# A change to a kernel

A Trainium2 kernel in raw Bass. Each change is traced through the code before it is run; then its result is given, and at the end why.

## The inputs

From the reference program:

~~~python
D_MODEL = 1024
BATCH = 1
SEQ = 256
DEPTH = 1
HEAD_DIM = 64
ATTN_GROUPS = ((128, 1), (512, 4), (2048, 16))
N_GROUPS = len(ATTN_GROUPS)
ATTN_HEADS_PER_GROUP = 4
ATTN_GROUP_WIDTH = ATTN_HEADS_PER_GROUP * HEAD_DIM
Q_BLOCK = 128
ROPE_THETA = 10000.0
RWKV_HEADS = 8
RWKV_WIDTH = RWKV_HEADS * HEAD_DIM
DECAY_LORA = 32
ICLR_LORA = 32
GATE_LORA = 96
RWKV_GN_EPS = 64e-5
D_FF = 4 * D_MODEL
PLE_DIM = 256
NORM_EPS = 1e-6
ATTN_QKV_COLS = 3 * N_GROUPS * ATTN_GROUP_WIDTH
RWKV_SPLITS = (RWKV_WIDTH, 2 * RWKV_WIDTH, 3 * RWKV_WIDTH,
               3 * RWKV_WIDTH + DECAY_LORA, 3 * RWKV_WIDTH + DECAY_LORA + ICLR_LORA)
RWKV_COLS = 3 * RWKV_WIDTH + DECAY_LORA + ICLR_LORA + GATE_LORA
GATE_COLS = 2 * D_MODEL
IN_COLS = ATTN_QKV_COLS + RWKV_COLS + GATE_COLS
SB_HEADS = 4
DSA_HEADS = 4
NSA_HEADS = 4
BRANCH_WIDTH = 4 * HEAD_DIM
IDX_HEADS = 4
IDX_DIM = 64
DSA_TOPK = 256
CMP_LEN = 32
CMP_STRIDE = 16
CMP_HIDDEN = 128
SEL_LEN = 64
SEL_TOPN = 16
WINDOW = 512
def setup_inputs(seed=0):
    out = dict(first_inputs(seed))
    for name, value in second_inputs(seed + 1).items():
        if name != "x":
            out[name + "_2"] = value
    return out
def setup_inputs(seed=0):
    import zlib
    import numpy as np
    out = dict(_drawn_inputs(seed))
    spreads = {}
    factors = {'rwkv_k_k': 6.16,
     'rwkv_k_a': 3.393,
     'rwkv_ln_w': 3.925,
     'rwkv_ln_b': 4.059,
     'mix_post_norm': 3.843,
     'ffn_pre_norm': 4.05,
     'ffn_post_norm': 4.598,
     'ple_post_norm': 4.829,
     'norm_mix_2': 3.307,
     'cmp_pos_k_2': 8.0,
     'cmp_w1_k_2': 3.588,
     'cmp_w2_k_2': 3.198,
     'cmp_pos_v_2': 6.583,
     'norm_mem_q_2': 8.0,
     'norm_mem_kv_2': 8.0,
     'norm_ffn_2': 2.813}
    for name, (base, spread) in spreads.items():
        noise = np.random.default_rng([zlib.crc32(name.encode()), seed]).standard_normal(out[name].shape)
        drawn = base * np.exp(spread * noise) if base else spread * noise
        out[name] = __import__('jax').numpy.asarray(drawn.astype(out[name].dtype))
    for name, factor in factors.items():
        out[name] = (out[name] * factor).astype(out[name].dtype)
    return out
~~~

## The kernel

This version passes the check below. Parts that the changes do not touch are left out, as marked.

~~~python
from contextlib import ExitStack
import itertools
import math
import numpy as np
import concourse.bass as bass
from concourse import mybir
F32 = mybir.dt.float32
F32R = mybir.dt.float32r
I32 = mybir.dt.int32
ALU = mybir.AluOpType
ACT = mybir.ActivationFunctionType
AX = mybir.AxisListType.X
# ... lines 13 to 97 left out
    def up(self, *name, by=1):
        self.n += by
        assert self.value.setdefault(name, self.n) == self.n, (self.handle, name)
        return self.handle
    def land(self, *name):
        return self.up(*name, by=16)
    def at(self, *name):
        assert self.value[name] if Count.known else True, name
        return self, self.value.get(name, 0)
Count.known = False
class Waits:
    def __init__(self, e):
        self.e, self.past = e, {}
    def wait_ge(self, count, value):
        if self.past.get(count, 0) < value:
            self.past[count] = value
            self.e.wait_ge(count.handle, value)
class Blank:
    def then_inc(self, sem, by=1):
        return self
    def wait_ge(self, sem, value):
        return self
# ... lines 120 to 135 left out
    def alone(self, g):
        while self.go("alone", g):
            pass
# ... lines 139 to 141 left out
    def beside(self, main, side, lag):
        more = self.go("side", side)
        n = 0
        while self.go("main", main):
            n += 1
            if n > lag and more:
                more = self.go("side", side)
        while more:
            more = self.go("side", side)
# ... lines 151 to 206 left out
def program(nc, A, consts, vecs, pt, out):
    with ExitStack() as ctx:
        Count.known = False
        counts = []
        def count(name):
            counts.append(Count(ctx.enter_context(nc.semaphore(name))))
            return counts[-1]
        PSUM = ctx.enter_context(nc.psum_tensor("psum", [128, 8, 512], F32))
# ... lines 215 to 258 left out
        def half_of(x, i, n):
            return x[:, i, 512 * n:512 * n + 512]
# ... lines 261 to 311 left out
        mt = view3(P + 11776, 2, 1024)
        tm = [view(P + 8704 + 512 * i, 512) for i in range(4)]
# ... lines 314 to 350 left out
        for i, (o_rel, o_acc, o_e, o_et) in enumerate(((P + 11264, P + 30760, P + 25128, P + 25640),
# ... lines 352 to 355 left out
        for i, (o_e, o_et, o_ec, o_etc) in enumerate(((P + 23080, P + 23592, P + 24616, P + 24104),
# ... lines 357 to 432 left out
        HEAD = {"ff": (2, plan_f), "in2": (2, plan_2), "fn": (1, plan_n)}
        DOWN = {"dn1": (A["w_ff_out"][0], hid1, 32, P + 3072, P + 19968), "dn2": (A["w_ffn_out_2"][0], hid2, 22, P + 3072, P + 17408)}
        WO = {"wo1": (A["w_out"][0], [P + 15360 + 2048 * n for n in range(4)], mHi, mLo),
# ... lines 436 to 442 stand in the diff
        x_in = [count("x_in0"), count("x_in1")]
        id_in, vec_in, const_in, lora_in, pt_in, xr_in, mem_in, cw2_in, out_done = [
            count(n) for n in ("id_in", "vec_in", "const_in", "lora_in", "pt_in", "xr_in", "mem_in", "cw2_in", "out_done")]
        w1_in = count("w1_in")
        gain_in = {k: count("gain_" + k) for k in ("ff", "pg", "in2", "fi")}
        slot_in = [count(f"slot_in{n}") for n in range(8)]
        ple_pe, ple_act = count("ple_pe"), count("ple_act")
        seam_pe, seam_act, seam_dve, seam_pool = [count("seam_" + n) for n in ("pe", "act", "dve", "pool")]
        head_pe = count("head_pe")
        z_act, z_dve, z_pool = count("z_act"), count("z_dve"), count("z_pool")
        split_act, split_dve = count("split_act"), count("split_dve")
        main_pe, main_act, main_dve, main_pool = [count("main_" + n) for n in ("pe", "act", "dve", "pool")]
# ... lines 455 to 461 stand in the diff
        dsa_pe, dsa_act, dsa_dve = [[count(f"dsa{i}_" + n) for i in range(2)] for n in ("pe", "act", "dve")]
        key_act, key_dve = count("key_act"), count("key_dve")
        cmp_pe, cmp_act, cmp_dve, cmp_pool = [count("cmp_" + n) for n in ("pe", "act", "dve", "pool")]
        nsa_pe, nsa_act, nsa_dve = [[count(f"nsa{i}_" + n) for i in range(2)] for n in ("pe", "act", "dve")]
        mem_pe, mem_act, mem_dve = [count("mem_" + n) for n in ("pe", "act", "dve")]
        init_dve, init_pool = count("init_dve"), count("init_pool")
# ... lines 468 to 476 left out
        def sync_program(e):
# ... lines 478 to 482 left out
            def load(name, n, pieces, *until):
                for event in tenant[n]:
                    q.wait_ge(*event)
                for j, piece in enumerate(pieces):
# ... lines 487 to 490 left out
            def stream(tag, turn):
                st = ST[tag]
                for j, (pieces, _) in enumerate(st.slots):
                    load((tag, j), turn[j % 3], [cols(*p) for p in pieces], main_pe.at(tag, j, 1))
            def head(tag, W, slots):
                for n, s in enumerate(slots):
                    load((tag, "head", n), s, [cols(W, c0, w, 0, 8, d0, 256) for c0, w, d0 in HEAD[tag][1][n][0]], head_pe.at(tag, n))
            def squares(tag, slots, n0=0):
                W = WO[tag][0]
                for n, s in enumerate(slots, n0):
                    load((tag, n), s, [cols(W, 512 * (n % 2), 512, 4 * (n // 2), 4, 0, 512)], wo_pe.at(tag, "y", 1, 1))
            def down(tag, ring, at):
                W, K = DOWN[tag][0], DOWN[tag][2]
                for n in range(K // 2):
                    load((tag, n), ring[(at + n) % 6], [cols(W, 0, 1024, 2 * n, 2, 0, 1024)], down_pe.at(tag, 1, 2 * n + 1))
            for n in range(2):
                _, src = cols(A["w_ple"][0], 512 * n, 512, 0, 2, 512 * n, 1024)(0)
                e.dma_start(w_ple[:, :, 512 * n:512 * n + 512], src).then_inc(ple_in[n].land("ple"), 16)
            stream("st1", (0, 2, 5))
            tenant[4], tenant[1], tenant[3] = [(main_pe.at("st1", j, 1),) for j in (22, 23, 23)]
# ... lines 511 to 528 stand in the diff
            tenant[6] = (seam_dve.at("in2", 1, "pt", 1), seam_act.at("in2", 1, "ps", 1))
            def up2(b, n):
                load((b, 0), n, [cols(A["w_up_2"][0, b], 0, 1024, 0, 2, 0, 1024)], up_pe.at(b, 1, 1))
            for j, (pieces, _) in enumerate(st.slots):
                load(("st2", j), (3, 0, 5)[j % 3], [cols(*p) for p in pieces], main_pe.at("st2", j, 1))
                if j == 1:
                    q.wait_ge(*wo_pe.at("pg", "y", 1, 1))
                    for h, name in enumerate(("cmp_w1_k_2", "cmp_w1_v_2")):
# ... lines 537 to 547 left out
            squares("wo2", (6,))
            q.wait_ge(*up_dve.at(1, 1, 1))
            e.dma_start(mem_sb, A["mem_2"][0].rearrange("(i p) d -> p i d", p=128)).then_inc(mem_in.land("mem"), 16)
            squares("wo2", (5, 1, 4), 1)
# ... lines 552 to 557 left out
            q.wait_ge(*wo_pe.at("wo2", "y", 1, 1))
            e.dma_start(gain["fi"], A["norm_final_2"].partition_broadcast(128)).then_inc(gain_in["fi"].land("gain"), 16)
            ring = (4, 2, 3, 0, 5, 1)
            head("fn", A["w_ffn_in_2"][0], ring[:1])
            for j, (pieces, _) in enumerate(ST["fn"].slots):
                load(("fn", j), ring[(1 + j) % 6], [cols(A["w_ffn_in_2"][0], *p[1:]) for p in pieces], main_pe.at("fn", j, 1))
            down("dn2", ring, 22)
# ... lines 565 to 567 left out
            e.dma_start(o_d[:, 1, 512:1024], half_of(XN, 1, 1)).then_inc(out_done.land(1, 1), 16)
            q.wait_ge(*out_done.at(1, 0))
        def tensor_program(e, turns):
            q = Waits(e)
            free = {b: () for b in range(8)}
            pa, pg = itertools.cycle((2, 3, 4)), itertools.cycle((0, 1))
# ... lines 574 to 595 left out
            def turn_parts(tag, i, x, made):
                for b in range(2):
                    q.wait_ge(*made(i, b))
                    n = turned_bank(tag, i, b)
                    p = bank(n)
                    for c in range(4):
                        t = tr(quarters(p)[:, c, :], x[:, i, 512 * b + 128 * c:512 * b + 128 * c + 128])
                    t.then_inc(wo_pe.up(tag, "t", i, b), 1)
                    free[n] = [wo_dve.at(tag, "tl", i, b)]
                    yield
            def seam(tag, i, at_once=False):
                yield
                if at_once:
                    for _ in turn(tag, i, XN):
                        pass
# ... lines 611 to 620 left out
            def head(tag, banks, freed, late):
                slots, plan = HEAD[tag]
                for i in range(2):
                    for n in range(slots):
# ... lines 625 to 629 left out
                        for j, m in enumerate(plan[n][1]):
# ... lines 631 to 645 left out
            def feature_chunk(st, j, b, widths, freed, late):
# ... lines 647 to 649 left out
                for h, m in enumerate(widths):
# ... lines 651 to 774 left out
            def down_first(tag):
                K = DOWN[tag][2]
# ... lines 777 to 780 left out
            def down_second(tag, read):
                K = DOWN[tag][2]
# ... lines 783 to 789 left out
            def down_columns(tag):
                K = DOWN[tag][2]
# ... lines 792 to 838 left out
            def rwkv():
# ... lines 840 to 1131 left out
                yield from strict()
                yield from turned()
                yield from chain()
# ... lines 1135 to 1141 stand in the diff
                for i in range(2):
                    for hh in range(2):
                        W = 128 * (i + 1)
# ... lines 1145 to 1187 left out
                        q.wait_ge(*main_act.at("v", 1, 1))
# ... lines 1189 to 1200 left out
            def up3(tag, K, ring):
                for i in range(2):
                    a = slice(128 * i, 128 * i + 128)
                    for n in range(2):
                        b = next(ring)
                        p = bank(b)
                        q.wait_ge(*up_dve.at(tag, "o", i if tag == "r" else 1))
                        for k in range(K):
                            q.wait_ge(*up_dve.at(tag, "w", k))
                            c = slice(512 * n, 512 * n + 512)
                            wh, wl = up_wh[tag][k][:, c], up_wl(tag, k)[:, c]
                            mm(p, up_oh[tag][:, k, a], wh, k == 0, False)
                            mm(p, up_oh[tag][:, k, a], wl, False, False)
                            t = mm(p, up_ol[tag][:, k, a], wh, False, k == K - 1)
# ... lines 1215 to 1221 stand in the diff
                for _ in range(4):
                    turns.go("up", ups)
# ... lines 1224 to 1234 stand in the diff
                n = HEAD[tag][0]
                for j in range(len(ST[tag].slots)):
                    if ST[tag].wide(j):
# ... lines 1238 to 1240 left out
            def seam_gate(i):
                yield
                yield from turn_parts("pg", i, H, lambda i, b: seam_dve.at("pg", i, "h", b))
# ... lines 1244 to 1253 left out
            def read2(n):
                return [main_act.at("qa", n) if n < 2 else rope_act.at("in2", n)]
            turns.beside(head("in2", (0, 2), read2, lambda n: rotate2(n - 1)), seam("in2", 1, True), 3)
            def main_b():
                for n in range(2, 7):
                    yield from feature_chunk(st2, n - 2, next(pg), plan_2[n][1], read2(n), lambda n=n: rotate2(n - 1))
# ... lines 1260 to 1266 stand in the diff
                    if r == 4:
                        yield from ups[0]
                        yield from ups[1]
            def stick():
                bs = [next(pa2) for _ in range(3)]
                p0, p1 = [bank(b) for b in bs[:2]], bank(bs[2])
                q.wait_ge(*main_act.at("qa", 1))
# ... lines 1274 to 1314 left out
                for i in range(2):
                    q.wait_ge(*main_act.at("vt2", i))
# ... lines 1317 to 1451 left out
            rows = turn_parts("wo2", 0, mt2, lambda i, b: up_dve.at(2, i, b))
# ... lines 1453 to 1458 left out
            def two_norms():
                rows = seam("mq", 0)
# ... lines 1461 to 1467 left out
            first_rows = block("wo2", 0, (0, 2))
# ... lines 1469 to 1561 left out
        def scalar_program(e, turns):
# ... lines 1563 to 1581 left out
            def turn_parts(tag, i):
                for b in range(2):
                    n = turned_bank(tag, i, b)
                    q.wait_ge(*wo_pe.at(tag, "t", i, b))
                    act(WO[tag][2][:, 4 * b:4 * b + 4, 128 * i:128 * i + 128], quarters(bank(n)), ACT.Identity,
                        scale=1.0 if tag == "pg" else 0.5).then_inc(wo_act.up(tag, "th", i, b), 1)
                    yield
# ... lines 1589 to 1627 left out
            def feature_chunk(st, j, widths, read):
                steps = 1 + len(widths)
# ... lines 1630 to 1648 left out
            def split_wo(tag, n, *events):
                whole, hi = slot(held(tag, n)), rview(WO[tag][1][n], 2048)
                q.wait_ge(*landed(tag, n))
                for event in events:
                    q.wait_ge(*event)
                for h in range(2):
                    c = slice(1024 * h, 1024 * h + 1024)
                    copy(hi[:, c], whole[:, c]).then_inc(wo_act.up(tag, "hi", n, h), 1)
# ... lines 1657 to 1715 left out
            def qkv():
# ... lines 1717 to 1719 left out
                def read_v(r, w):
                    return lambda i, p: copy(vtok[:, i, 512 * r:512 * r + w], p[:, 0:w]).then_inc(main_act.up("v", r, i), 1)
# ... lines 1722 to 1726 left out
            def gate(r):
                def read(i, p):
                    if r < 2:
                        q.wait_ge(*rw_pe.at("X21"))
                    act(gates_sb[:, i, 512 * r:512 * r + 512], p, ACT.Tanh, scale=0.5).then_inc(main_act.up("g1", r, i), 1)
# ... lines 1732 to 1876 left out
            def attention():
# ... lines 1878 to 1903 left out
                over = at_pe.at("o", 1, 1)
                up_rows("a", 0, 2, at_act.at("o", 1, 1))
                yield
                for k in range(2):
                    up_columns("a", k, over)
                    yield
                up_rows("r", 0, 1, over, rw_dve.at("o", 0))
                yield
                for k in range(2):
                    up_columns("r", k, over)
                    yield
            def up_columns(tag, k, over):
                q.wait_ge(*landed(tag, k // 2))
                q.wait_ge(*over)
                copy(up_wh[tag][k], slot(held(tag, k // 2))[:, 1024 * (k % 2):1024 * (k % 2) + 1024]).then_inc(up_act.up(tag, "w", k), 1)
            def up_rows(tag, i, n, *events):
# ... lines 1920 to 1922 left out
                copy(up_oh[tag][:, :, a], up_o[tag][:, :, a]).then_inc(up_act.up(tag, "o", i + n - 1), 1)
# ... lines 1924 to 1931 left out
            ups = up_a()
            over = [rw_dve.at("o", 1), rw_pe.at("yt", 1)]
            def rwkv_up():
                for n in range(4):
                    next(rw_bank)
                    if n == 0:
# ... lines 1938 to 1943 stand in the diff
                yield from turns.paired(gates(), attention())
                for _ in range(4):
                    turns.go("up", ups)
# ... lines 1947 to 1955 stand in the diff
            def seam(tag, i, banks):
                for n in range(2):
                    q.wait_ge(*wo_pe.at("wo1", "y", i, n))
# ... lines 1959 to 1962 left out
            first_rows = block()
            for _ in range(3):
                turns.go("wo", first_rows)
            turns.beside(first_rows, turn_parts("wo1", 1), 1)
            turns.beside(block(), seam("ff", 0, (0, 2)), 9)
            def relu2(n, b):
                if n >= 2:
                    q.wait_ge(*main_dve.at("ff", n - 2))
                act(rl[n % 2], halves(bank(b)), ACT.Relu).then_inc(main_act.up("ff", n), 1)
            def swiglu(n, b):
                if n >= 2:
                    q.wait_ge(*main_dve.at("fn", n - 2))
                act(sl[n % 2], bank(b)[:, 0:256], ACT.Sigmoid).then_inc(main_act.up("fn", n), 1)
            def low_sum(tag, n, b):
                if n >= HEAD[tag][0] + 3:
                    q.wait_ge(*main_dve.at(tag, n - 2, "x"))
                copy(rh[n % 2], PSUM[:, b:b + 2, 256:512]).then_inc(main_act.up(tag, n, "x"), 1)
            def swiglu_wide(n, b):
# ... lines 1981 to 1983 left out
                act(sl[n % 2], rl[n % 2][:, 0, :], ACT.Sigmoid).then_inc(main_act.up("fn", n), 1)
# ... lines 1985 to 2000 left out
            def seam_gate(i):
# ... lines 2002 to 2004 left out
                for n in ((0, 1, 2), (3,))[i]:
                    split_wo("pg", n)
                yield
                yield from turn_parts("pg", i)
# ... lines 2009 to 2013 left out
            def seam_ple(i, banks):
                for b in range(2):
                    q.wait_ge(*wo_pe.at("pg", "t", i, b))
                def gate(n):
                    q.wait_ge(*wo_pe.at("pg", "y", i, n))
                    act(half_of(XN, i, n), bank(banks[n]), ACT.Sigmoid).then_inc(seam_act.up("in2", i, "sg", n), 1)
                def gated(n):
                    q.wait_ge(*seam_dve.at("in2", i, "pe", n))
                    post_square("in2", i, n, half_of(pE, i, n))
# ... lines 2023 to 2035 left out
            def read2(n, b):
                if n < 2:
                    copy(QA[:, 2 * n:2 * n + 2, :], halves(bank(b))).then_inc(main_act.up("qa", n), 1)
# ... lines 2039 to 2042 left out
            def read_vt(i, p):
                copy(vt[:, i, 0:256], p[:, 0:256])
                act(g12[:, 12 * i:12 * i + 12], p[:, 448:460], ACT.Tanh, scale=0.5).then_inc(main_act.up("vt2", i), 1)
            def main_b():
                for n in range(2, 7):
                    b = next(pg)
                    yield from feature_chunk(st2, n - 2, plan_2[n][1], lambda: read2(n, b))
                    if n == 6:
                        q.wait_ge(*rope_pool.at("in2", 5))
                        for m, half in enumerate(half_rows[::-1]):
# ... lines 2053 to 2057 left out
            pa2 = itertools.cycle((2, 3, 4))
# ... lines 2059 to 2065 left out
            ups = [up_0(), up_steps(), up_steps()]
            def gate_parts(r, n):
# ... lines 2068 to 2073 left out
                if (r, n) == (5, 4):
                    split_wo("wo2", 0, stick_act.at("o"), up_pe.at(0, 1, 1))
                if (r, n) == (5, 6):
                    up_rows(2, 0, 2, up_pe.at(0, 1, 1), *attended(2))
            def gates_main():
                for r in range(6):
                    def read(i, p):
                        if r >= 2:
                            q.wait_ge(*cmp_pe.at("w1", 3, 1))
                        act(half_of(gate2[r // 2], i, r % 2), p, ACT.Tanh, scale=0.5).then_inc(main_act.up("g2", r, i), 1)
                    for n, _ in enumerate(token_range(st2, 7 + 2 * r, 2, read)):
                        gate_parts(r, n)
                        yield
                    if r == 4:
                        yield from ups[0]
                        yield from ups[1]
# ... lines 2090 to 2181 left out
            rows = turn_parts("wo2", 0)
# ... lines 2183 to 2193 left out
            first_rows = block()
# ... lines 2195 to 2201 left out
            def two_norms():
                rows = seam_add("mq", 0)
# ... lines 2204 to 2249 left out
            for n in range(2):
                q.wait_ge(*seam_dve.at("fi", 1, "add", n))
                act(rh[n], halves(half_of(H, 1, n)), ACT.Square, accum=norm_ss["fi", 1][:, n:n + 1]).then_inc(seam_act.up("fi", 1, "sq", n), 1)
            q.wait_ge(*seam_dve.at("fi", 1, "hg", 0))
            q.wait_ge(*seam_pool.at("fi", 1, "nr"))
            act(half_of(XN, 1, 0), half_of(XN, 1, 0), ACT.Identity, scale=norm_ss["fi", 1][:, 4:5]).then_inc(seam_act.up("fi", 1, "y"), 1)
            q.wait_ge(*seam_act.at("fi", 1, "y"))
            e.dma_start(o_d[:, 1, 0:512], half_of(XN, 1, 0)).then_inc(out_done.land(1, 0), 16)
        def vector_program(e, turns):
# ... lines 2259 to 2284 left out
            def gained(tag, i, n, y):
# ... lines 2286 to 2288 left out
                tt(half_of(XN, i, n), y, gain[tag][:, 512 * n:512 * n + 512], ALU.mult).then_inc(seam_dve.up(tag, i, "pt", n), 1)
            def post_norm(tag, i, rows, h, hsrc, between=nothing):
# ... lines 2291 to 2302 left out
                for n in range(2):
                    q.wait_ge(*seam_dve.at(tag, i, "pt", n))
                    stt(half_of(h, i, n), half_of(XN, i, n), rs, half_of(hsrc, i, n), ALU.mult, ALU.add).then_inc(seam_dve.up(tag, i, "h", n), 1)
# ... lines 2306 to 2316 left out
            def turn_parts(tag, i):
                a = slice(128 * i, 128 * i + 128)
                for b in range(2):
                    n = turned_bank(tag, i, b)
                    q.wait_ge(*wo_act.at(tag, "th", i, b))
                    stt(WO[tag][3][:, 4 * b:4 * b + 4, a], quarters(bank(n)), 1.0 if tag == "pg" else 0.5,
                        WO[tag][2][:, 4 * b:4 * b + 4, a].bitcast(F32), ALU.mult, ALU.subtract) \
                        .then_inc(wo_dve.up(tag, "tl", i, b), 1)
                    yield
# ... lines 2326 to 2381 left out
            def split_wo(tag, n, parts=(0, 1)):
                whole, hi, lo_ = slot(held(tag, n)), rview(WO[tag][1][n], 2048), rview(slot_at(held(tag, n)), 2048)
                for h in parts:
                    c = slice(1024 * h, 1024 * h + 1024)
                    q.wait_ge(*wo_act.at(tag, "hi", n, h))
                    tt(lo_[:, c], whole[:, c], hi[:, c].bitcast(F32), ALU.subtract).then_inc(wo_dve.up(tag, "lo", n, h), 1)
# ... lines 2388 to 2447 left out
            def rwkv():
# ... lines 2449 to 2555 left out
                def strict():
# ... lines 2557 to 2560 left out
                    for i in range(2):
                        for p in range(2):
# ... lines 2563 to 2565 left out
                            for n, (x, r) in enumerate(((XA4[i], lower), (XB4[i], upper))):
                                e.copy_predicated(x[r, :, p, :], rep(first_sub[r], 4).bitcast(I32), quarters(o[r, 256:512])) \
                                    .then_inc(rw_dve.up("xl", i, p, n), 1)
                    for i in range(2):
                        q.wait_ge(*rw_dve.at("ls", i, 1))
                        for g, (x, r, w) in enumerate(((XA[i], lower, upper), (XB[i], upper, lower))):
# ... lines 2572 to 2612 left out
                        e.tensor_copy(TL[i][lower], o[half_rows[1 - i]]).then_inc(rw_dve.up("S", i), 1)
# ... lines 2614 to 2647 left out
                yield from chain()
                yield from state(0)
                yield from turns.paired(second(), normed(0))
# ... lines 2651 to 2658 stand in the diff
                ma = const(C_MA, 768)
                yield
                yield
                for i in range(2):
                    for hh in range(2):
                        W, nb = 128 * (i + 1), 3 * (i + 1)
                        bs = [bank(next(pa)) for _ in range(i + 2)]
                        for par in range(2):
# ... lines 2667 to 2677 left out
                            for n, (ps, mask, dst) in enumerate(pieces):
# ... lines 2679 to 2709 left out
            def up_columns(tag, k):
                c = slice(1024 * (k % 2), 1024 * (k % 2) + 1024)
                q.wait_ge(*up_act.at(tag, "w", k))
                tt(up_wl(tag, k), slot(held(tag, k // 2))[:, c], up_wh[tag][k].bitcast(F32), ALU.subtract).then_inc(up_dve.up(tag, "w", k), 1)
            def up_rows(tag, i, n):
                a = slice(128 * i, 128 * (i + n))
# ... lines 2716 to 2726 stand in the diff
                    for n in range(2):
                        p = bank(next(ring))
                        q.wait_ge(*up_pe.at(tag, i, n))
                        for event in events:
                            q.wait_ge(*event)
                        read(i, n, p)
                        yield
            def read_a(i, n, p):
                stt(half_of(mt, i, n), half_of(gates_sb, i, n), 1.0, p, ALU.add, ALU.mult).then_inc(up_dve.up("a", i, n), 1)
# ... lines 2736 to 2744 stand in the diff
                yield from turns.paired(gates(), attention())
                for _ in range(4):
                    turns.go("up", ups)
# ... lines 2748 to 2756 stand in the diff
            def seam(tag, i):
                q.wait_ge(*xr_in.at("xr"))
                post_norm(tag, i, {n: bank((0, 2, 1, 3)[2 * i + n]) for n in range(i, 2)}, H, xr)
                norm(tag, i, H[:, i, :], XN[:, i, :])
# ... lines 2761 to 2766 left out
            first_rows = block()
            for _ in range(3):
                turns.go("wo", first_rows)
            turns.beside(first_rows, turn_parts("wo1", 1), 1)
            turns.beside(block(), seam("ff", 0), 9)
            def relu2(n, b):
                q.wait_ge(*main_act.at("ff", n))
                tt(hid1[:, 2 * n:2 * n + 2, :], halves(bank(b)), rl[n % 2], ALU.mult).then_inc(main_dve.up("ff", n), 1)
            def sums(tag, n, b):
                if n >= 2:
                    q.wait_ge(*main_dve.at(tag, n - 2))
                q.wait_ge(*main_act.at(tag, n, "x"))
# ... lines 2779 to 2783 left out
            def swiglu_wide(n, b):
                if n < 22:
                    sums("fn", n, b)
                if n - 1 > HEAD["fn"][0]:
                    m = n - 1
                    s, x = sl[m % 2], rl[m % 2]
                    q.wait_ge(*main_act.at("fn", m))
# ... lines 2791 to 2793 left out
            def swiglu(n, b):
                p, s = bank(b), sl[n % 2]
                q.wait_ge(*main_act.at("fn", n))
# ... lines 2797 to 2815 left out
            def seam_gate(i):
                rows = {n: bank((0, 2, 1, 3)[2 * i + n]) for n in range(2)}
                if i == 0:
                    post_norm("pg", 0, rows, H, H)
                    for n in range(3):
                        split_wo("pg", n)
                else:
                    post_norm("pg", 1, rows, H, H, lambda h: split_wo("pg", 3, () if h else (0, 1)))
                yield
                yield from turn_parts("pg", i)
# ... lines 2826 to 2829 left out
            def ple_gated(i, n):
                q.wait_ge(*seam_act.at("in2", i, "sg", n))
                tt(half_of(pE, i, n), half_of(pE, i, n), half_of(XN, i, n), ALU.mult).then_inc(seam_dve.up("in2", i, "pe", n), 1)
            def ple_gained(i, n):
                q.wait_ge(*seam_dve.at("in2", i, "pe", n))
                gained("in2", i, n, half_of(pE, i, n))
# ... lines 2836 to 2857 left out
            def read_vt(i, p):
                if i == 0:
                    q.wait_ge(*rope_pool.at("in2", 5))
                    for m, half in enumerate(half_rows):
# ... lines 2862 to 2864 left out
                q.wait_ge(*main_act.at("vt2", i))
# ... lines 2866 to 2876 left out
            pa2 = itertools.cycle((2, 3, 4))
            def read_up2(b):
                def read(i, n, p):
                    m, g = half_of(mt2, i, n), half_of(gate2[b], i, n)
                    stt(g, g, 1.0, p, ALU.add, ALU.mult).then_inc(up_dve.up(b, i, n, *(["read"] if b else [])), 1)
                    if b:
                        q.wait_ge(*up_dve.at(b, i, n, "read"))
                        q.wait_ge(*up_dve.at(b - 1, i, n))
                        tt(m, m, g, ALU.add).then_inc(up_dve.up(b, i, n), 1)
                return read
            def up_0(reads):
                for n in range(4):
# ... lines 2889 to 2892 left out
                    next(reads)
                    yield
            def gate_parts(r, n):
                if r in (4, 5) and n in (3, 4):
                    up_columns(2 * (r - 4), n - 3)
                if r in (4, 5) and n == 7:
                    up_rows(2 * (r - 4), 0, 2)
                if (r, n) == (5, 5):
                    split_wo("wo2", 0)
            ups = [up(b, [main_act.at("g2", 2 * b + 1, 1)], read_up2(b),
                      itertools.cycle(((5, 0, 1), (0, 1, 5), (5, 3, 4, 1))[b])) for b in range(3)]
            def gates_main():
                for r in range(6):
                    for n, _ in enumerate(token_range(st2, 7 + 2 * r, 2, nothing, nothing)):
                        gate_parts(r, n)
                        yield
                    if r == 4:
                        yield from up_0(ups[0])
                        yield from ups[1]
# ... lines 2912 to 3074 left out
            for _ in range(2):
                turns.go("up", ups[2])
            split_wo("wo2", 1)
            turns.go("up", ups[2])
            rows = later()
            turns.go("rows", rows)
            turns.alone(ups[2])
            turns.alone(rows)
            split_wo("wo2", 2)
            split_wo("wo2", 3)
            for _ in turn_parts("wo2", 0):
                pass
# ... lines 3087 to 3091 left out
            first_rows = block()
# ... lines 3093 to 3095 left out
            def seam_add(tag, i, event, banks, name):
                for n in range(2):
                    q.wait_ge(*event(n))
                    tt(half_of(H, i, n), half_of(H, i, n), bank(banks[n]), ALU.add).then_inc(seam_dve.up(tag, i, "add", n), 1)
# ... lines 3100 to 3102 left out
            def two_norms():
                rows = seam_add("mq", 0, lambda n: wo_pe.at("wo2", "y", 0, n), (0, 2), "norm_mem_q_2")
                next(rows)
# ... lines 3106 to 3110 left out
                yield from rows
# ... lines 3112 to 3115 left out
            turns.beside(product(), seam_add("mq", 1, lambda n: wo_pe.at("wo2", "y", 1, n), (1, 3), "norm_mem_q_2"), 2)
            turns.alone(product())
            pm = [itertools.cycle((2, 3, 4)), itertools.cycle((5, 6, 7))]
# ... lines 3119 to 3150 left out
            def final(i, banks):
                ss, rs = norm_ss["fi", i][:, 3:4], norm_ss["fi", i][:, 4:5]
                q.wait_ge(*down_pe.at("dn2", i, 21))
                for n in range(2):
                    tt(half_of(H, i, n), half_of(H, i, n), bank(banks[n]), ALU.add).then_inc(seam_dve.up("fi", i, "add", n), 1)
# ... lines 3156 to 3160 left out
            def last_half(n, b):
                tt(half_of(H, 1, n), half_of(H, 1, n), bank(b), ALU.add).then_inc(seam_dve.up("fi", 1, "add", n), 1)
                q.wait_ge(*seam_dve.at("fi", 1, "add", n))
                tt(half_of(XN, 1, n), half_of(H, 1, n), gain["fi"][:, 512 * n:512 * n + 512], ALU.mult).then_inc(seam_dve.up("fi", 1, "hg", n), 1)
# ... lines 3165 to 3178 left out
            ts(half_of(XN, 1, 1), half_of(XN, 1, 1), ss[:, 4:5], None, ALU.mult, None).then_inc(seam_dve.up("fi", 1, "y"), 1)
        def gpsimd_program(e, turns):
# ... lines 3181 to 3218 left out
            def steps(n):
                for _ in range(n):
                    yield
            def nothing(*_):
                pass
# ... lines 3224 to 3230 left out
            for _ in range(2):
                turns.alone(steps(2))
# ... lines 3233 to 3248 left out
            def rwkv():
# ... lines 3250 to 3253 left out
                yield from steps(3)
# ... lines 3255 to 3261 left out
                yield from steps(13)
                def normed(i):
                    yield from steps(2)
# ... lines 3265 to 3268 left out
                    yield from steps(4)
                q.wait_ge(*rw_pool.at("h0"))
                q.wait_ge(*rw_dve.at("kt"))
                for i in range(2):
                    e.memset(UA[i][half_rows[1]], 0.0).then_inc(rw_pool.up("ua", i), 1)
                    q.wait_ge(*rw_pool.at("ua", i))
# ... lines 3275 to 3281 stand in the diff
            def fills():
                yield from qkv()
                yield from turns.paired(gates(), attention())
                for _ in range(4):
                    turns.go("up", ups)
# ... lines 3287 to 3293 stand in the diff
                root(tag, i, "nr", "nm", 4)
                yield from steps(3)
            first_rows = steps(11)
            for _ in range(3):
                turns.go("wo", first_rows)
            turns.beside(first_rows, steps(2), 1)
            turns.beside(steps(11), seam("ff", 0, True), 9)
# ... lines 3301 to 3305 left out
            def seam_gate(i):
                root("pg", i, "pr", "pm", 2)
                yield from steps(3)
            turns.beside(ff_in("ff"), seam("ff", 1, True), 2)
            turns.beside(steps(4), seam_gate(0), 2)
            turns.beside(steps(11), seam_gate(1), 8)
            turns.beside(steps(11), seam("in2", 0, True), 9)
# ... lines 3313 to 3326 left out
            ups = [steps(4) for _ in range(3)]
            def gates_main():
                for r in range(6):
                    yield from token_range(st2, 7 + 2 * r, 2, nothing)
                    if r == 4:
                        yield from ups[0]
                        yield from ups[1]
            def nsa_keys():
# ... lines 3335 to 3342 left out
                yield from steps(3)
                yield steps(9), steps(9)
            turns.drive(gates_main(), nsa_keys(), steps(9), steps(9), steps(8))
            for _ in range(2):
                turns.go("up", ups[2])
            turns.go("up", ups[2])
            rows = steps(2)
            turns.go("rows", rows)
            turns.alone(ups[2])
            turns.alone(rows)
            def fill():
                yield from steps(2)
# ... lines 3355 to 3357 left out
            def two_norms():
                rows = seam("mq", 0, False)
                next(rows)
                yield from steps(7)
                yield from rows
            first_rows = steps(11)
            for _ in range(3):
                turns.go("wo", first_rows)
            turns.beside(first_rows, fill(), 0)
            turns.beside(steps(11), two_norms(), 3)
            turns.beside(steps(4), seam("mq", 1, False), 2)
            turns.alone(steps(4))
            sides = [steps(3), steps(3)]
# ... lines 3371 to 3373 left out
            turns.alone(steps(2))
            turns.beside(steps(2), seam("fn", 0, False), 99)
            turns.beside(ff_in("fn"), seam("fn", 1, False), 1)
            root("fi", 0, "nr", "nm", 4)
            turns.alone(steps(4))
# ... lines 3379 to 3387 left out
        for f, turns in zip((gpsimd_program, scalar_program, tensor_program, vector_program), logs):
            f(Blank(), turns)
        for turns in logs:
# ... lines 3391 to 3437 left out
~~~

## The check

Each version is built for the chip and then run in the instruction-level simulator with its race detector on. The run must end, and the outputs must be finite and agree with the reference within bounds. A version can fail by a data race, a semaphore race, a deadlock, NaN or inf, wrong values, a read of memory that it has not written, or a refusal by the build. The simulator fills memory that was never written with NaN and refuses most reads of bytes that still belong to an earlier tile.

## Change 1, to the kernel above

~~~diff
--- before.py
+++ after.py
@@ -436,7 +436,7 @@
               "pg": (A["w_ple_gate"][0], [P + 11776, P + 13824, P + 15872, P + 3072], gh, gl),
               "wo2": (A["w_out_2"][0], [P + 26152, P + 28200, P + 19968, P + 17920], m2Hi, m2Lo)}
         def turned_bank(tag, i, b):
-            return {"wo1": (5, 6, 7, 5), "pg": (5, 6, 7, 5), "wo2": (5, 6, 7, 4)}[tag][2 * i + b]
+            return {"wo1": (5, 6, 7, 4), "pg": (5, 6, 7, 5), "wo2": (5, 6, 7, 4)}[tag][2 * i + b]
         def order_1():
             return itertools.chain("msmmmsmmmsmmmsmsm", "msmsm" * 8, "msmsmms", "mms" * 10, "ms" * 4, "mms" * 7, "ms", "mms" * 4, "ms" * 2, "m" * 14, itertools.cycle("ms"))
         ple_in = [count("ple_in0"), count("ple_in1")]
@@ -455,7 +455,7 @@
         rope_pe, rope_act, rope_dve, rope_pool = [count("rope_" + n) for n in ("pe", "act", "dve", "pool")]
         rw_pe, rw_act, rw_dve, rw_pool = [count("rwkv_" + n) for n in ("pe", "act", "dve", "pool")]
         at_pe, at_act, at_dve = [count("attn_" + n) for n in ("pe", "act", "dve")]
-        up_pe, up_act, up_dve = [count("up_" + n) for n in ("pe", "act", "dve")]
+        up_pe, up_act, up_dve, up_pool = [count("up_" + n) for n in ("pe", "act", "dve", "pool")]
         wo_pe, wo_act, wo_dve = [count("wo_" + n) for n in ("pe", "act", "dve")]
         down_pe, down_act, down_dve = [count("down_" + n) for n in ("pe", "act", "dve")]
         stick_pe, stick_act, stick_dve = [count("stick_" + n) for n in ("pe", "act", "dve")]
@@ -511,18 +511,18 @@
             load(("a", 0), 0, [cols(A["w_attn_up"][0], 0, 1024, 0, 2, 0, 1024)], up_pe.at("a", 1, 1))
             for k in range(2):
                 load(("r", k), (2, 4)[k], [cols(A["w_rwkv_up"][0], 0, 1024, 2 * k, 2, 0, 1024)], up_pe.at("r", 1, 1))
-            squares("wo1", (3, 5, 1, 2))
-            ring = (0, 4, 3, 5, 2, 1)
+            squares("wo1", (3, 5, 1, 0))
+            ring = (2, 4, 3, 5, 0, 1)
             q.wait_ge(*rw_dve.at("o", 1))
             e.dma_start(xr, x_d).then_inc(xr_in.land("xr"), 16)
-            q.wait_ge(*up_dve.at("m", 1, 1))
+            q.wait_ge(*up_pool.at("m", 1, 1))
             for tag, name in (("ff", "mix_post_norm"), ("pg", "ffn_post_norm"), ("in2", "ple_post_norm")):
                 e.dma_start(gain[tag], A[name].rearrange("a n -> (a n)").partition_broadcast(128)).then_inc(gain_in[tag].land("gain"), 16)
             head("ff", A["w_ff_in"][0], ring[:2])
             for j, (pieces, _) in enumerate(ST["ff"].slots):
                 load(("ff", j), ring[(2 + j) % 6], [cols(A["w_ff_in"][0], *p[1:]) for p in pieces], main_pe.at("ff", j, 1))
             down("dn1", ring, 16)
-            squares("pg", (3, 5, 2, 0))
+            squares("pg", (3, 5, 0, 2))
             head("in2", w2in, (4, 1))
             st = ST["st2"]
             tenant[7] = (stick_act.at("o"),)
@@ -1135,7 +1135,12 @@
                 yield from state(0)
                 yield from turns.paired(second(), normed(0))
                 yield from normed(1)
-                yield from up3("r", 4, rw_bank)
+                rows = up3("r", 4, rw_bank)
+                for n in range(4):
+                    if n == 3:
+                        yield from turn_parts("wo1", 0, mt, lambda i, b: up_pool.at("m", i, b))
+                    next(rows)
+                    yield
             def attention():
                 yield
                 yield
@@ -1215,7 +1220,7 @@
                         t.then_inc(up_pe.up(tag, i, n), 1)
                         free[b] = [up_dve.at(tag, i, n, *(["read"] if tag in (1, 2) else []))]
                         yield
-            ups = up3("a", 2, pg)
+            ups = up3("a", 2, iter((1, 2, 3, 0)))
             def fills():
                 yield from qkv()
                 yield from turns.paired(gates(), attention())
@@ -1224,11 +1229,10 @@
                     yield
             turns.mix(fills(), rwkv(), order_1())
             turns.alone(ups)
-            turns.alone(turn_parts("wo1", 0, mt, lambda i, b: up_dve.at("m", i, b)))
             first_rows = block("wo1", 0, (0, 2))
             for _ in range(3):
                 turns.go("wo", first_rows)
-            turns.beside(first_rows, turn_parts("wo1", 1, mt, lambda i, b: up_dve.at("m", i, b)), 1)
+            turns.beside(first_rows, turn_parts("wo1", 1, mt, lambda i, b: up_pool.at("m", i, b)), 1)
             turns.beside(block("wo1", 1, (1, 3)), seam("ff", 0), 9)
             def ff_in(tag):
                 yield from head(tag, (0, 1, 2), lambda n: [main_dve.at(tag, n)], nothing)
@@ -1260,7 +1264,7 @@
                 yield from token_range(st2, 5, 2, 464, lambda i: [main_act.at("vt2", i), main_dve.at("vt2", i)], lambda: rotate2(6))
             turns.alone(main_b())
             pa2 = itertools.cycle((2, 3, 4))
-            ups = [up3(0, 2, itertools.cycle((5, 0, 1))), up3(1, 2, itertools.cycle((0, 1, 5))), up3(2, 2, itertools.cycle((5, 3, 4, 1)))]
+            ups = [up3(0, 2, itertools.cycle((5, 1, 0))), up3(1, 2, itertools.cycle((1, 0, 5))), up3(2, 2, itertools.cycle((5, 3, 4, 1)))]
             def gates_main():
                 for r in range(6):
                     yield from token_range(st2, 7 + 2 * r, 2, 512, lambda i, r=r: [main_act.at("g2", r, i)], nothing)
@@ -1938,6 +1942,11 @@
                         up_rows("r", 1, 1, rw_dve.at("o", 1))
                     if n < 2:
                         split_wo("wo1", n, *over)
+                    if n == 2:
+                        for m in (2, 3):
+                            split_wo("wo1", m, *over)
+                    if n == 3:
+                        yield from turn_parts("wo1", 0)
                     yield
             def fills():
                 yield from qkv()
@@ -1947,9 +1956,6 @@
                     yield
             turns.mix(fills(), rwkv(), order_1())
             turns.alone(ups)
-            turns.alone(turn_parts("wo1", 0))
-            for n in (2, 3):
-                split_wo("wo1", n, *over)
             def block():
                 for _ in range(8 + 3):
                     yield
@@ -2651,8 +2657,17 @@
                 yield from normed(1)
                 yield from rwkv_up()
             def rwkv_up():
+                reads_a = up("a", [main_act.at("g1", 1, 1)], read_a, iter((1, 2, 3, 0)))
+                reads_r = up("r", [main_act.at("g1", 3, 1)], read_r, rw_bank)
                 up_rows("r", 1, 1)
-                for n, _ in enumerate(up("r", [main_act.at("g1", 3, 1)], read_r, rw_bank)):
+                next(reads_a)
+                for n in range(4):
+                    if n < 3:
+                        next(reads_a)
+                    if n == 3:
+                        yield
+                        yield
+                    next(reads_r)
                     split_wo("wo1", n // 2, (n % 2,))
                     yield
             def attention():
@@ -2716,11 +2731,9 @@
                 q.wait_ge(*up_act.at(tag, "o", i + n - 1))
                 tt(up_ol[tag][:, :, a], up_o[tag][:, :, a], up_oh[tag][:, :, a].bitcast(F32), ALU.subtract).then_inc(up_dve.up(tag, "o", i + n - 1), 1)
             def up_a():
-                reads = up("a", [main_act.at("g1", 1, 1)], read_a)
                 for n in range(4):
                     if n < 3:
                         up_columns("r", 1 + n)
-                    next(reads)
                     yield
             def up(tag, events, read, ring=pg):
                 for i in range(2):
@@ -2736,9 +2749,6 @@
             def read_r(i, n, p):
                 x = tm[2 * i + n]
                 stt(x, half_of(gates_sb, i, 2 + n), 1.0, p, ALU.add, ALU.mult).then_inc(up_dve.up("r", i, n), 1)
-                q.wait_ge(*up_dve.at("a", i, n))
-                q.wait_ge(*up_dve.at("r", i, n))
-                tt(half_of(mt, i, n), half_of(mt, i, n), x, ALU.add).then_inc(up_dve.up("m", i, n), 1)
             ups = up_a()
             def fills():
                 yield from qkv()
@@ -2748,9 +2758,10 @@
                     yield
             turns.mix(fills(), rwkv(), order_1())
             turns.alone(ups)
-            turns.alone(turn_parts("wo1", 0))
             for n in (2, 3):
                 split_wo("wo1", n)
+            for _ in turn_parts("wo1", 0):
+                pass
             def block():
                 for _ in range(8 + 3):
                     yield
@@ -3275,7 +3286,16 @@
                 yield from steps(1 + 2 + 12 + 3)
                 yield from turns.paired(steps(5), normed(0))
                 yield from normed(1)
-                yield from steps(4)
+                for n in range(4):
+                    if n == 3:
+                        yield from steps(2)
+                    add(n // 2, n % 2)
+                    yield
+            def add(i, n):
+                x = half_of(mt, i, n)
+                q.wait_ge(*up_dve.at("a", i, n))
+                q.wait_ge(*up_dve.at("r", i, n))
+                tt(x, x, tm[2 * i + n], ALU.add).then_inc(up_pool.up("m", i, n), 1)
             def attention():
                 yield from steps(25 + 7)
             ups = steps(4)
@@ -3287,7 +3307,6 @@
                     yield
             turns.mix(fills(), rwkv(), order_1())
             turns.alone(ups)
-            turns.alone(steps(2))
             def seam(tag, i, post, more=3):
                 if post:
                     root(tag, i, "pr", "pm", 2)
~~~

### Trace

1. The hunks, in order.
- `turned_bank`: wo1 goes from (5,6,7,5) to (5,6,7,4).
- A new semaphore count `up_pool`.
- Sync: the fourth wo1 square goes to slot 0 instead of 2; the ring becomes (2,4,3,5,0,1); the gain loads wait on `up_pool` "m"; pg slots become (3,5,0,2).
- Tensor rwkv: the two wo1 transposes for i=0 come before the fourth "r" row.
- Tensor "a" rows use banks 1,2,3,0; the separate wo1 turn is removed, and the turn for i=1 waits on `up_pool`.
- Tensor second layer: up 0 uses (5,1,0) and up 1 uses (1,0,5).
- Scalar: splits 2 and 3 and the i=0 turn move into the rwkv tail.
- Vector: "a" reads move into `rwkv_up`, `read_r` loses its add, and the i=0 turn comes last.
- Pool: `add` does the four sums.

2. Do the step counts of the rwkv tail still agree? Tensor yields 4 plus 2 from `turn_parts`. Scalar yields 4 plus 2, vector 4 plus the two bare yields, Pool 4 plus `steps(2)`. All four give 6. The removed `turns.alone` of two steps is gone on every engine, and the vector drains its turn with a plain `for`, which touches no log.

3. Is the Pool add ordered and legal? `add(i, n)` waits for `up_dve.at("a", i, n)` and `up_dve.at("r", i, n)`, which are the writes of `mt` and `tm[2 * i + n]`. Both are SBUF views, so the rule that GpSimd cannot touch PSUM is kept. It is in place, one core to its own partitions. The transposes wait on `up_pool.at("m", i, b)`, and the gain load waits on m(1,1), the fourth increment. The name has one writer on each path. `tt` for Pool is bound in a left-out line.

4. "a" rows: tensor takes banks 1,2,3,0 and the vector `up("a", ..., iter((1, 2, 3, 0)))` takes the same. Four draws leave `pg` on each engine, an even number for a cycle of two, so the later parity is the same. Each bank is used once. `free[b] = [up_dve.at(tag, i, n)]` then holds back `block("wo1", 0, (0, 2))`. The two rings match.

5. Could the early turn deadlock? Tensor waits for m(0,0) and m(0,1) after three "r" rows. Vector reads a(0,0), then a(0,1) and r(0,0), then a(1,0) and r(0,1), so both sums can be made before r(1,1) provided the "a" rows are issued earlier under `order_1`. The fourth "r" row must not take bank 5 or 6, because those wait for "tl", which the vector does only after reading r(1,1). The start phase of `rw_bank` is in a left-out line. Not decidable here.

6. Slots: wo1 n=3 in slot 0 waits `up_pe.at("a", 1, 1)` through the tenant. `head("ff")` takes ring[:2] = 2,4, tenants `up_pe.at("r", 1, 1)`. ff has 2 head and 14 stream loads; dn1 starts at 16 and its indices run to 31. The last six, 26..31, are slots 3,5,0,1,2,4. pg (3,5,0,2) and in2 (4,1) follow that release order. The tenant events close this.

7. Removed waits: the fourth wo1 load used to wait for r(1,1), so `xr` was behind it; now `xr` has only a(1,1) and `rw_dve.at("o", 1)`. Scalar splits 2 and 3 were behind "t" of wo1 and now have `over`. Whether these bytes overlap live "r" operands is set by left-out address lines. Open, no fault claimed.

8. Second layer, tensor: `up3(0, 2, itertools.cycle((5, 1, 0)))` writes rows (0,0),(0,1),(1,0),(1,1) to banks 5,1,0,5. `up3(1, ...)` with (1,0,5) writes 1,0,5,1. Is the reader changed too? The vector still builds `ups` with `itertools.cycle(((5, 0, 1), (0, 1, 5), (5, 3, 4, 1))[b])`, and no hunk touches that line. Its `up` does `p = bank(next(ring))`, so it reads 5,0,1,5 and then 0,1,5,0.

9. Follow row (0,1) of up 0. Tensor writes bank 1 and increments `up_pe` for (0, 0, 1). Vector waits for that value and `main_act.at("g2", 1, 1)`, then reads bank 0. Tensor goes on to row (1,0) in bank 0. Its bank wait is `free[0]`, last set by a gate read on scalar, and its operand waits are `up_dve` "o" and "w". None is the vector's read of (0,1), because that event was recorded in `free[1]`. So TensorE writes bank 0 over 128 partitions while VectorE may be reading bank 0, with nothing between. The Trainium skill's PSUM page says two engines on one bank and quadrant at once is a collision, and that the hardware does not arbitrate.

10. Could some other wait order them? Row (1,0) has operands split before row (0,0), since `up_rows(0, 0, 2)` covers both halves, so no later vector event is needed. Row (1,1) in bank 5 waits for read (0,0), which precedes the bad read. The pair stays unordered. Up 1 repeats the fault: row (0,0) is written to bank 1 and read from 0; row (0,1) is written to 0 while the vector may read it.

11. The values would be wrong as well: read (0,1) takes bank 0's gate data or the next row's product. The unordered pair is present in every schedule and the race detector meets it during the run, before outputs are compared.

12. Weighing: the certain fault is the unmatched ring of up 0 and up 1. The earlier doubts (phase of `rw_bank`, early `xr`, early splits) rest on unseen lines and are only possible. The expected first failure is a data race on PSUM bank 0 between the up 0 matmuls and the vector's read; wrong values come second.

Verdict before the run: it fails with a data race (chance of passing: 4 in 100).

### Result

The version failed with a data race.

~~~text
PsumBankConflict: PSUM bank conflict (core 0): DVE READ(psum) and the earlier PE WRITE(psum) both use PSUM bank 0, partitions 0-31, and nothing orders them: the earlier instruction is PE instruction #3882 and engine DVE is only synchronized with PE instructions through #3876.
Prior Instruction I-6056 :  PE Matmult out=[dt.float32@psum_set:[[4096, 128], [1, 512]]] in=[dt.float32r@parts24_set+1576:[[4096, 128], [1, 512]], dt.float32r@parts14_set+384:[[1536, 128], [1, 128]]] start_tensor_calc=False stop_tensor_calc=True tile_size=(128, 128) tile_position=(0, 0)  update:S[up_pe]++1
Current Instruction I-8869 : DVE TensorScalarPtr wait:S[up_pe]>=10 out=[dt.float32@high_set+512:[[19488, 128], [1, 512]]] in=[dt.float32@high_set+512:[[19488, 128], [1, 512]], 1, dt.float32@psum_set:[[4096, 128], [1, 512]]] op0=AluOpType.add reverse0=False op1=AluOpType.mult reverse1=False apply_transpose=False is_tensor_scalar_addr=False is_scalar_tensor_tensor=True is_tensor_tensor_scan=False negate_second_output=False  update:S[up_dve]++1
~~~

## Trying a fix

Steps 8 and 9 found this fault. DVE waits for `up_pe` 10, up 0 row (0,1), synchronized through PE #3876, yet reads bank 0. PE #3882, six matmuls later, ends row (1,0) there. The vector rings must follow the tensor's; editing them keeps the change's new bank order.

~~~diff
--- before.py
+++ after.py
@@ -2912,5 +2912,5 @@
                     split_wo("wo2", 0)
             ups = [up(b, [main_act.at("g2", 2 * b + 1, 1)], read_up2(b),
-                      itertools.cycle(((5, 0, 1), (0, 1, 5), (5, 3, 4, 1))[b])) for b in range(3)]
+                      itertools.cycle(((5, 1, 0), (1, 0, 5), (5, 3, 4, 1))[b])) for b in range(3)]
             def gates_main():
                 for r in range(6):
~~~

The vector will read 5,1,0,5 for up 0, 1,0,5,1 for up 1 and 5,3,4,1 for up 2, as the tensor writes them, and each `free[b]` then names the read of its own bank. The first layer's rows were passed without a report before this point. Remaining risks are a later bank user in left-out lines that relies on the old order, and values not yet compared. Both look small, since the tensor keeps its release list per bank. Chance of passing: 88 in 100.

The patched version passed the check.

The pass confirms that the fault is cured: reads and writes now use the same banks, with no wait added and no part of the change given up. The up 0 and up 1 rings were mended in one line, and the first message concerns up 0 alone, so the need for the up 1 half rests on the code. The patched version was not run on a chip.

## Why change 1 failed

The rule is that a row product must be read from the bank it was written to, since only that read is recorded in `free[b]`. It comes from the code. Before the change the vector rings `(5, 0, 1)` and `(0, 1, 5)` equalled the tensor's, which protected these rows.

A chip would be harmed (not run): the read takes the wrong bank, and by the PSUM page a collision raises an error and mostly gives a colliding read wrong data.

The trace in hindsight. The forecast of the trace was right. Steps 8 and 9 decided it, with the exact pair of a read and a write in bank 0. Step 6 has one false claim: "follow that release order". The last six dn1 loads use slots 3, 5, 0, 1, 2, 4, but the takers are 3, 5, 0, 2, 4, 1; the tenant waits still cover it. Step 9's "last set by a gate read on scalar" rests on left-out lines, as do parts of steps 5 and 7. The patched version keeps all those lines and passes, so the doubts about the phase of `rw_bank`, the early `xr` and the early splits are settled for the simulator only. The up 1 mismatch of step 10 was real in the code, is not named by the message, and is absent from the patched version.

To carry over. When the bank ring of a producer is reordered on one engine, find the separately written ring of every consumer and run both by hand, row by row. A semaphore that names the row does not protect a read that goes to another bank.
